# A change to a kernel

A Trainium2 kernel in raw Bass for eight cores. Each change is traced through the code before it is run; then its result is given, and at the end why.

## The inputs

From the reference program:

~~~python
D_MODEL = 1024
BATCH = 1
SEQ = 2048
DEPTH = 2
DEC_BATCH = 8
DEC_SEQ = 8
PAST_LEN = 8192
PAGE_SIZE = 128
SB_HEADS = 8
SB_HEAD_DIM = 64
SB_WIDTH = SB_HEADS * SB_HEAD_DIM
SB_BLOCK = 128
SB_BIAS_INIT = -6.0
GDN_HEADS = 4
GDN_DK = 128
GDN_DV = 128
GDN_QK_WIDTH = GDN_HEADS * GDN_DK
GDN_V_WIDTH = GDN_HEADS * GDN_DV
GDN_QKV_WIDTH = 2 * GDN_QK_WIDTH + GDN_V_WIDTH
GDN_CONV = 4
GDN_CHUNK = 64
SC_WIDTH = D_MODEL
SC_CONV = 3
AB_IN_COLS = 4 * SB_WIDTH + GDN_QKV_WIDTH + GDN_V_WIDTH + 2 * GDN_HEADS
AB_MIX_WIDTH = SB_WIDTH + GDN_V_WIDTH
L_AB = (DEPTH + 1) // 2
L_C = DEPTH // 2
NORM_EPS = 1e-6
kernel_name = "stickbreak_gdn_shortconv_hybrid_step"
_drawn_inputs = setup_inputs
def setup_inputs(seed: int = 0) -> dict:
    key = jax.random.key(seed)
    ks = jax.random.split(key, 24)
    f32 = jnp.float32
    n_pages = PAST_LEN // PAGE_SIZE
    n_used = DEC_BATCH * n_pages
    n_pool = n_used + max(1, n_used // 4)
    page_table = jax.random.permutation(ks[0], n_pool)[:n_used].reshape(DEC_BATCH, n_pages).astype(jnp.int32)
    dt = jnp.exp(jax.random.uniform(ks[1], (L_AB, GDN_HEADS), f32, np.log(1e-3), np.log(1e-1)))
    return {
        "x_prompt": jax.random.normal(ks[2], (BATCH, SEQ, D_MODEL), f32),
        "x_sample": jax.random.normal(ks[3], (DEC_BATCH, DEC_SEQ, D_MODEL), f32),
        "cache_sb_k": jax.random.normal(ks[4], (L_AB, n_pool, PAGE_SIZE, SB_HEADS, SB_HEAD_DIM), f32),
        "cache_sb_v": jax.random.normal(ks[5], (L_AB, n_pool, PAGE_SIZE, SB_HEADS, SB_HEAD_DIM), f32),
        "state_gdn": jax.random.normal(ks[6], (L_AB, DEC_BATCH, GDN_HEADS, GDN_DK, GDN_DV), f32) * GDN_DK ** -0.5,
        "state_gdn_conv": jax.random.normal(ks[7], (L_AB, DEC_BATCH, GDN_CONV - 1, GDN_QKV_WIDTH), f32),
        "state_sconv": jax.random.normal(ks[8], (L_C, DEC_BATCH, SC_CONV - 1, SC_WIDTH), f32),
        "page_table": page_table,
        "norm_w": 1.0 + 0.02 * jax.random.normal(ks[9], (DEPTH, D_MODEL), f32),
        "ab_w_in": jax.random.normal(ks[10], (L_AB, D_MODEL, AB_IN_COLS), f32) * D_MODEL ** -0.5,
        "ab_sb_bias": SB_BIAS_INIT + 0.5 * jax.random.normal(ks[19], (L_AB, SB_HEADS), f32),
        "ab_conv_w": jax.random.normal(ks[11], (L_AB, GDN_CONV, GDN_QKV_WIDTH), f32) * GDN_CONV ** -0.5,
        "ab_a_log": jnp.log(jax.random.uniform(ks[12], (L_AB, GDN_HEADS), f32, 1.0, 16.0)),
        "ab_dt_bias": dt + jnp.log(-jnp.expm1(-dt)),
        "ab_out_norm_w": 1.0 + 0.02 * jax.random.normal(ks[13], (L_AB, GDN_DV), f32),
        "ab_w_out": jax.random.normal(ks[14], (L_AB, AB_MIX_WIDTH, D_MODEL), f32) * AB_MIX_WIDTH ** -0.5,
        "sc_w_in": jax.random.normal(ks[15], (L_C, D_MODEL, 4 * SC_WIDTH), f32) * D_MODEL ** -0.5,
        "sc_conv_w": jax.random.normal(ks[16], (L_C, SC_CONV, SC_WIDTH), f32) * SC_CONV ** -0.5,
        "sc_w_out": jax.random.normal(ks[17], (L_C, SC_WIDTH, D_MODEL), f32) * SC_WIDTH ** -0.5,
        "final_norm_w": 1.0 + 0.02 * jax.random.normal(ks[18], (D_MODEL,), f32),
    }
def setup_inputs(seed=0):
    import zlib
    import numpy as np
    out = dict(_drawn_inputs(seed))
    spreads = {}
    factors = {'ab_sb_bias': 36.608,
     'ab_out_norm_w': 5.01,
     'final_norm_w': 8.407,
     'cache_sb_k': 8.0,
     'cache_sb_v': 8.0}
    for name, (base, spread) in spreads.items():
        noise = np.random.default_rng([zlib.crc32(name.encode()), seed]).standard_normal(out[name].shape)
        drawn = base * np.exp(spread * noise) if base else spread * noise
        out[name] = jnp.asarray(drawn.astype(out[name].dtype))
    for name, factor in factors.items():
        out[name] = (out[name] * factor).astype(out[name].dtype)
    return out
~~~

## The kernel

This version passes the check below. Parts that the changes do not touch are left out, as marked.

~~~python
from contextlib import ExitStack
import numpy as np
import concourse.bass as bass
from concourse import mybir
F32 = mybir.dt.float32
F32R = mybir.dt.float32r
I32 = mybir.dt.int32
ACT = mybir.ActivationFunctionType
ALU = mybir.AluOpType
P = 128
D = 1024
KC = D // P
NCORE = 8
SEQ = 2048
OWN = SEQ // NCORE
TS = 8
HALO = 8
T = SEQ + TS
WIN0 = SEQ - OWN - HALO
WQ = OWN + HALO
WIN = WQ + TS
EPS = 1e-6
SBH, SBD = 8, 64
SBW = SBH * SBD
GH = 4
PAGE = 128
NPAGE = 64
# ... lines 28 to 33 left out
Q0, Z0, GZ0 = 0, 4, 8
# ... lines 35 to 43 left out
    def sb(self, name, shape, dt=F32):
        return self.ctx.enter_context(self.nc.sbuf_tensor(f"{self.name}_{name}", shape, dt))
    def psum(self, name, shape):
        return self.ctx.enter_context(self.nc.psum_tensor(f"{self.name}_{name}", shape, F32))
    def sem(self, name):
        self.sems.append(self.nc.alloc_semaphore(f"{self.name}_{name}"))
        return self.sems[-1]
# ... lines 51 to 54 left out
def norm_and_rows(nc, name, src, w_dram, w_rows_dram, const_dram, xh, xl, consts, dst, stored):
    NX, NB, NRAW, LAG = 4, 6, 4, 3
# ... lines 57 to 60 left out
    W = widths[-1]
# ... lines 62 to 75 left out
        acc = st.psum("acc", [P, NB, 512])
        w_in, const_set, consts_in = st.sem("w_in"), st.sem("const_set"), st.sem("consts_in")
# ... lines 78 to 80 left out
        squared, summed, rstd_set, scaled = (st.sem(s) for s in ("squared", "summed", "rstd_set", "scaled"))
# ... lines 82 to 214 left out
        mm = pe.matmul(out, w_lo(c), x_hi(c), start=False, stop=(c == KC - 1))
    return mm
class Weights:
    def __init__(self, st, w_dram, raws, splits, used):
        self.nc, self.w_dram, self.raws, self.splits, self.used = st.nc, w_dram, raws, splits, used
# ... lines 220 to 225 left out
    def load(self, sp, n):
        if n >= self.raws:
            sp.wait_ge(self.ready, n - self.raws + 1)
        sp.dma_start(self.raw[:, n % self.raws], self.w_dram[n]).then_inc(self.loaded[n % self.raws], 16)
    def round(self, eng, n):
# ... lines 231 to 233 left out
        copy = eng.copy if eng is self.nc.scalar else eng.tensor_copy
        copy(self.hi[:, n % self.splits], self.raw[:, n % self.raws]).then_inc(self.rounded, 1)
    def subtract(self, eng, n):
# ... lines 237 to 239 left out
    def product(self, pe, out, n, xh, xl, cols, x_split=None):
# ... lines 241 to 243 left out
def project(nc, name, w_dram, plan, xh, xl, stored):
    NB, RAWS, SPLITS = 6, 3, 3
# ... lines 246 to 249 left out
    with Stage(nc, name) as st:
# ... lines 251 to 253 left out
        acc = st.psum("acc", [P, NB, 512])
# ... lines 255 to 257 left out
        def work(eng, mine, copy, done, split):
            for n in range(SPLITS):
                split(eng, n)
            for n in range(len(plan)):
                for k, (m, g) in enumerate(items):
# ... lines 263 to 267 left out
                    at = g.start - plan[n][0][0].start
# ... lines 269 to 299 left out
def convolve(dve, parts, w, taps):
    for i in range(taps):
        for y, x in parts:
            v = x[:, i:i + y.shape[-1]]
            if i == 0:
                ins = dve.tensor_scalar(y, v, w[:, 0:1], None, ALU.mult)
            else:
                ins = dve.scalar_tensor_tensor(y, v, w[:, i:i + 1], y, ALU.mult, ALU.add)
        if i < taps - 1:
            dve.drain()
    return ins
GDN_PLAN = [x for h in range(GH) for x in ((h, OWN_WINDOW, P ** -0.5), (GH + h, CTX, 1.0), (2 * GH + h, CTX, None))]
def project_gdn(nc, name, w_dram, par_dram, xh, xl, kv_dst, q_dst, tail_dram, tail_stored):
    H = GDN_TAPS - 1
    NPAR = H + GDN_TAPS
    N, NB = len(GDN_PLAN), 6
    items = [(n, g) for n, (_, groups, _) in enumerate(GDN_PLAN) for g in groups]
    first_item = [min(k for k, (m, _) in enumerate(items) if m == n) for n in range(N)] + [len(items)]
    cols = [slice(g[0].start, g[-1].stop) for _, g, _ in GDN_PLAN]
    width = [c.stop - c.start for c in cols]
    normed_blocks = [n for n in range(N) if GDN_PLAN[n][2] is not None]
    sum_groups = {n: [slice(a, min(a + GW, width[n])) for a in range(0, width[n], GW)] for n in normed_blocks}
    sums_before = {n: sum(len(sum_groups[m]) for m in normed_blocks if m < n) for n in normed_blocks}
    with Stage(nc, name) as st:
# ... lines 324 to 330 left out
        par = st.sb("par", [P, N, NPAR])
        tail = st.sb("tail", [P, N, 2 * H])
        ones, eps = st.sb("ones", [P, P]), st.sb("eps", [P, 1])
        acc = st.psum("acc", [P, NB, 512])
        ss = st.psum("ss", [P, 2, 512])
        const_set, par_in = st.sem("const_set"), st.sem("par_in")
        convolved, activated = st.sem("convolved"), st.sem("activated")
        squared, summed, logs = st.sem("squared"), st.sem("summed"), st.sem("logs")
        rstd_set, normed = st.sem("rstd_set"), st.sem("normed")
        tail_out = st.sem("tail_out")
        stored = [st.sem(f"stored{b}") for b in range(2)]
        block = st.block()
        def to(n):
            part, h = divmod(GDN_PLAN[n][0], GH)
            return kv_dst[(2 * h + part - 1) * P:(2 * h + part) * P] if part else q_dst[h * P:(h + 1) * P]
        @block.sync
        def _(sp):
            sp.dma_start(par[:], par_dram).then_inc(par_in, 16)
            for n in range(N):
                w.load(sp, n)
            sp.wait_ge(tail_out, N)
# ... lines 352 to 354 left out
        def _(pool):
            for n in range(N):
                w.subtract(pool, n)
        @block.tensor
        def _(pe):
            pe.wait_ge(const_set, 2)
            def sums(n):
                pe.wait_ge(squared, normed_blocks.index(n) + 1)
                for m, g in enumerate(sum_groups[n]):
                    k = sums_before[n] + m
                    if k >= 2:
                        pe.wait_ge(logs, k - 1)
                    pe.matmul(ss[:, k % 2, 0:g.stop - g.start], ones[:], sq[:, g],
                              start=True, stop=True).then_inc(summed, 1)
            for n in range(N):
                pe.wait_ge(w.ready, n + 1)
                for k in range(first_item[n], first_item[n + 1]):
                    if k >= NB:
                        pe.wait_ge(copied, k - NB + 1)
                    g = items[k][1]
                    w.product(pe, acc[:, k % NB, 0:g.stop - g.start], n, xh, xl, g).then_inc(product, 1)
# ... lines 376 to 378 left out
        def _(act):
            act.wait_ge(const_set, 2)
            def roots(n):
# ... lines 382 to 384 left out
                for m, g in enumerate(sum_groups[n]):
                    k = sums_before[n] + m
                    act.wait_ge(summed, k + 1)
                    nc.scalar.activation(rstd[:, g], ss[:, k % 2, 0:g.stop - g.start], ACT.Ln,
                                         bias=eps[:, 0:1]).then_inc(logs, 1)
                act.wait_ge(logs, sums_before[n] + len(sum_groups[n]))
                nc.scalar.activation(rstd[:, 0:width[n]], rstd[:, 0:width[n]], ACT.Exp, scale=-0.5).then_inc(rstd_set, 1)
            def store_normed(n):
                act.wait_ge(normed, normed_blocks.index(n) + 1)
                act.dma_start(to(n), y[:, n % 2, 0:width[n]]).then_inc(stored[n % 2], 16)
            for n in range(2):
                w.round(act, n)
            for n in range(N):
# ... lines 398 to 400 left out
                for k in range(first_item[n], first_item[n + 1]):
                    act.wait_ge(product, k + 1)
                    g = items[k][1]
                    at = H + g.start - cols[n].start
                    nc.scalar.copy(x[:, at:at + g.stop - g.start], acc[:, k % NB, 0:g.stop - g.start]).then_inc(copied, 1)
                if n + 2 < N:
# ... lines 407 to 412 left out
                if n in normed_blocks:
                    i = normed_blocks.index(n)
                    if i:
                        act.wait_ge(summed, sums_before[n])
                    nc.scalar.activation(sq[:, 0:width[n]], y_n, ACT.Square).then_inc(squared, 1)
                else:
                    act.dma_start(to(n), y_n).then_inc(stored[b], 16)
                if n - 1 in normed_blocks:
                    store_normed(n - 1)
            for b in range(2):
                act.wait_ge(stored[b], 16 * ((N + 1 - b) // 2))
        @block.vector
        def _(dve):
            dve.memset(ones[:], 1.0).then_inc(const_set, 1)
            dve.memset(eps[:], EPS).then_inc(const_set, 1)
            dve.memset(x[:, 0:H], 0.0)
            dve.wait_ge(par_in, 16)
            def scale(n):
                dve.wait_ge(rstd_set, normed_blocks.index(n) + 1)
                y_n = y[:, n % 2, 0:width[n]]
                dve.scalar_tensor_tensor(y_n, y_n, GDN_PLAN[n][2], rstd[:, 0:width[n]], ALU.mult, ALU.mult
                                         ).then_inc(normed, 1)
            for n in range(N):
                prompt = width[n] - TS
                y_n, taps = y[:, n % 2], par[:, n, H:]
                early = GDN_PLAN[n][1][-1].start - cols[n].start
                dve.tensor_copy(xs[:, 0:H], par[:, n, 0:H])
                if n >= 2:
                    dve.wait_ge(stored[n % 2], n // 2 * 16)
                if early:
                    dve.wait_ge(copied, first_item[n + 1] - 1)
                    convolve(dve, [(y_n[:, 0:early], x[:, 0:H + early])], taps, GDN_TAPS)
                dve.wait_ge(copied, first_item[n + 1])
                dve.tensor_copy(xs[:, H:], x[:, H + prompt:H + prompt + TS])
                dve.drain()
                dve.tensor_copy(tail[:, n, 0:H], x[:, prompt:prompt + H])
                dve.tensor_copy(tail[:, n, H:], xs[:, TS:]).then_inc(tail_out, 1)
                convolve(dve, [(y_n[:, early:prompt], x[:, early:H + prompt]), (y_n[:, prompt:prompt + TS], xs)],
                         taps, GDN_TAPS).then_inc(convolved, 1)
                if n - 1 in normed_blocks:
                    scale(n - 1)
                dve.drain()
def constants():
    k, q = np.arange(P)[:, None], np.arange(P)[None, :]
# ... lines 457 to 462 stand in the diff
        later=-1e30 * (k > q),
        from_here=1e30 * (q >= k),
# ... lines 465 to 746 stand in the diff
def page_rows():
    return np.repeat(np.arange(P, dtype=np.int32)[:, None], NPAGE, 1)
def sample_attention(nc, name, k_dram, vb_dram, win_dram, bias_dram, bias_rows_dram, pages_dram, page_rows_dram,
                     pool_dram, consts, heads_dram, mix):
    NP = 8
    NX = NPAGE // NP
    HQ = SBH * TS
    NC = SBH // 2
    C2 = 2 * TS
    W = NP * HQ
    assert W == 512
    with Stage(nc, name) as st:
        kvp = st.sb("kvp", [P, 3, NP, NC * PAGE + SBW])
        kp, vp = kvp[:, :, :, 0:NC * PAGE], kvp[:, :, :, NC * PAGE:]
        v_hi, v_lo = (st.sb(s, [P, 2, NP, SBW], F32R) for s in ("v_hi", "v_lo"))
        pages, row, index = (st.sb(s, [P, NPAGE], I32) for s in ("pages", "row", "index"))
        qn, kn, zn = (st.sb(s, [P, NC, TS]) for s in ("qn", "kn", "zn"))
        qb = st.sb("qb", [P, NC, HQ])
        vn = st.sb("vn", [TS, SBW])
        heads = st.sb("heads", [2 * HQ, SBW])
        pick = st.sb("pick", [2 * HQ, TS])
        bias = st.sb("bias", [1, SBH])
        bias_rows = st.sb("bias_rows", [HQ, 1])
        zb = st.sb("zb", [HQ, NP * PAGE])
        bias_row = st.sb("bias_row", [1, SBH, TS])
        ones_row = st.sb("ones_row", [1, P])
        ident, suffix, earlier, masked = (consts[s] for s in ("ident", "suffix", "earlier", "not_earlier"))
        minus = st.sb("minus", [P, P])
        mask_new = st.sb("mask_new", [TS, HQ])
        t, sp, acc, a = (st.sb(s, [P, 2, W]) for s in ("t", "sp", "acc", "a"))
        a_pair = st.sb("a_pair", [P, 2, NP, 2, HQ], F32R)
        carry_in = st.sb("carry_in", [P, HQ])
        total = st.sb("total", [2 * HQ, SBW])
        o = st.sb("o", [P, NC, TS])
        z = st.psum("z", [P, 2, 512])
        out = st.psum("out", [P, 2, 512])
        zq = st.psum("zq", [HQ, 2, 512])
        picked = st.psum("picked", [P, 512])
        table_in, proj_in, bias_in = st.sem("table_in"), st.sem("proj_in"), st.sem("bias_in")
        indexed, late_in = st.sem("indexed"), st.sem("late_in")
        page_in = [[st.sem(f"page_in{b}{half}") for half in range(2)] for b in range(3)]
        ready, total_set, masked_out, head_picked = (st.sem(s) for s in (
            "ready", "total_set", "masked_out", "head_picked"))
        new_scores, new_abs, new_exp, new_logs, new_plus, new_carried, new_weights, new_used, new_done = (
            st.sem(f"new_{s}") for s in ("scores", "abs", "exp", "logs", "plus", "carried", "weights", "used", "done"))
        scores, biased, z_turned = st.sem("scores"), st.sem("biased"), st.sem("z_turned")
        absolute, shrunk, logs = st.sem("absolute"), st.sem("shrunk"), st.sem("logs")
        v_rounded, v_split = st.sem("v_rounded"), st.sem("v_split")
        plus, summed, carried = st.sem("plus"), st.sem("summed"), st.sem("carried")
        exps, weights, used, added = (st.sem(s) for s in ("exps", "weights", "used", "added"))
        stored = st.sem("stored")
        block = st.block()
        @block.sync
        def _(sp_):
            sp_.dma_start(pages[:], pages_dram).then_inc(table_in, 16)
            sp_.dma_start(row[:], page_rows_dram).then_inc(table_in, 16)
            for dst, src in ((qn, win_dram[Q0 * P:(Q0 + NC) * P, WQ:]), (kn, k_dram[:, SEQ:])):
                sp_.dma_start(dst[:], by_chunk(src)).then_inc(proj_in, 16)
            sp_.dma_start(zn[:], by_chunk(win_dram[Z0 * P:(Z0 + NC) * P, WQ:])).then_inc(late_in, 16)
            for part in range(2):
                rows = slice(part * HQ, (part + 1) * HQ)
                sp_.dma_start(heads[rows], heads_dram[:, 0:SBW]).then_inc(late_in, 16)
                sp_.dma_start(pick[rows], heads_dram[:, SBW:]).then_inc(late_in, 16)
            sp_.wait_ge(new_done, 1)
            sp_.dma_start(by_chunk(mix[0:SBW, WQ:]), o[:]).then_inc(stored, 16)
            sp_.wait_ge(stored, 16)
        @block.gpsimd
        def _(pool):
            pool.wait_ge(indexed, 1)
            for x in range(NX):
                b = x % 3
                if x >= 3:
                    pool.wait_ge(scores, x - 2)
                    pool.wait_ge(v_split, x - 2)
                for p in range(NP):
                    at = index[:, x * NP + p:x * NP + p + 1]
                    pool.indirect_dma_start(kvp[:, b, p], None, pool_dram, bass.IndirectOffsetOnAxis(ap=at, axis=0)
                                            ).then_inc(page_in[b][p // (NP // 2)], 16)
        @block.tensor
        def _(pe):
            pe.wait_ge(proj_in, 16 * 3)
            pe.wait_ge(ready, 1)
            pe.matmul(z[0:TS, 0, 0:HQ], ones_row[:, 0:TS], bias_row[:].rearrange("a h q -> a (h q)"), start=True,
                      stop=False, skip_group_check=True)
            for c in range(NC):
                mm = pe.matmul(z[0:TS, 0, c * C2:(c + 1) * C2], kn[:, c], qb[:, c, c * C2:(c + 1) * C2],
                               start=False, stop=True, skip_group_check=True)
            mm.then_inc(new_scores, 1)
            pe.wait_ge(new_plus, 1)
            pe.matmul(z[0:TS, 0, 0:HQ], suffix[0:TS, 0:TS], sp[0:TS, 0, 0:HQ], start=False, stop=True,
                      skip_group_check=True)
            pe.matmul(z[0:TS, 0, 0:HQ], ident[0:TS, 0:TS], mask_new[:], start=False, stop=True,
                      skip_group_check=True).then_inc(new_carried, 1)
            pe.wait_ge(new_weights, 1)
            pe.matmul(out[0:HQ, 0], a[0:TS, 0, 0:HQ], vn[:], start=True, stop=True).then_inc(new_used, 1)
            def score(x, half):
                b = x % 3
                if x and half == 0:
                    pe.wait_ge(biased, x)
                pe.wait_ge(page_in[b][half], (x // 3 + 1) * 16 * (NP // 2))
                for c in range(NC):
                    keys = kp[:, b].rearrange("d p (c k) -> d p c k", c=NC)[:, half * (NP // 2):(half + 1) * (NP // 2), c]
                    mm = pe.matmul(zq[:, half].rearrange("r (p k) -> r p k", k=PAGE), qb[:, c], keys,
                                   start=(c == 0), stop=(c == NC - 1))
                if half:
                    mm.then_inc(scores, 1)
            def turn(x):
                b = x % 2
                pe.wait_ge(biased, x + 1)
                if x >= 2:
                    pe.wait_ge(exps, x - 1)
                for p in range(NP):
                    mm = pe.matmul(z[:, b, p * HQ:(p + 1) * HQ], zb[:, p * PAGE:(p + 1) * PAGE],
                                   ident[0:HQ, 0:HQ], is_transpose=True, start=(p == 0), stop=True,
                                   skip_group_check=True)
                mm.then_inc(z_turned, 1)
            def carry(x):
                b = x % 2
                pe.wait_ge(plus, x + 1)
                pe.matmul(z[:, b], suffix[:], sp[:, b], start=False, stop=True, skip_group_check=True)
                pe.wait_ge(summed, x + 1)
                pe.matmul(z[:, b], minus[:], acc[:, b], start=False, stop=True,
                          skip_group_check=True).then_inc(carried, 1)
            def apply(x, half):
                b = x % 2
                if half == 0:
                    pe.wait_ge(v_split, x + 1)
                    pe.wait_ge(weights, x + 1)
                    if x >= 2:
                        pe.wait_ge(added, x - 1)
                    else:
                        pe.wait_ge(total_set, 1)
                for p in range(half * (NP // 2), (half + 1) * (NP // 2)):
                    pe.matmul(out[:, b], a_pair[:, b, p].rearrange("k a r -> k (a r)"), v_hi[:, b, p],
                              start=(p == 0), stop=False, skip_group_check=True)
                    mm = pe.matmul(out[0:HQ, b], a_pair[:, b, p, 0], v_lo[:, b, p],
                                   start=False, stop=(p == NP - 1), skip_group_check=True)
                if half:
                    mm.then_inc(used, 1)
# ... lines 886 to 905 left out
        def _(act):
            act.dma_start(vn[:], vb_dram[SEQ:, 0:SBW]).then_inc(proj_in, 16)
            act.dma_start(bias[:], bias_dram).then_inc(bias_in, 16)
# ... lines 909 to 921 left out
            def add_bias(x):
# ... lines 923 to 925 left out
                nc.scalar.activation(zb[:].rearrange("r (a k) -> r a k", a=2), zq[:], ACT.Identity,
                                     bias=bias_rows[:, 0:1]).then_inc(biased, 1)
# ... lines 928 to 1043 left out
BLK = 32
PER = P // BLK
HALF = P // 2
def gdn(nc, name, kv_dram, q_dram, vb_dram, win_dram, rate_dram, out_w_dram, consts, same_block_dram, state_dram, mix,
# ... lines 1048 to 1054 left out
    NGROUP = NCH // GROUP
    ORDER = [SAMPLE, *range(NCH)]
# ... lines 1057 to 1060 left out
    before = lambda j, n=1: ORDER[ORDER.index(j) - n] if ORDER.index(j) >= n else None
    out_before = lambda j: outs[outs.index(j) - 1] if outs.index(j) else None
    STEPS = [("decay", ORDER[0])]
# ... lines 1064 to 1076 left out
    R = ("old0", "old1", "v_new0", "v_new1", "update0", "update1")
# ... lines 1078 to 1083 left out
    blocks, solved, solved_t = (nc.dram_tensor(f"{name}_{s}", (NGROUP * P, BLK * BLK), F32, kind="Internal").ap()
# ... lines 1085 to 1088 left out
        rows = m[j * H * PER:(j + 1) * H * PER].rearrange("(h d) (i c) -> d i h c", d=PER, c=BLK)
# ... lines 1090 to 1093 left out
    with Stage(nc, name) as st:
# ... lines 1095 to 1098 left out
        q, gate, o, qk = (mat(s, 4) for s in ("q", "gate", "o", "qk"))
# ... lines 1100 to 1105 left out
        ones, eps = st.sb("ones", [P, P]), st.sb("eps", [P, 1])
        ident_r = st.sb("ident_r", [P, P], F32R)
        from_here, later = (st.sb(s, [P, H, P], F32R) for s in ("from_here", "later"))
# ... lines 1109 to 1123 left out
        L, M = ([st.psum(f"{s}{n}", [P, H, P]) for n in range(2)] for s in "LM")
        key_in, kv_in = ([st.sem(f"{s}{b}") for b in range(5)] for s in ("key_in", "kv_in"))
        q_in, gate_in = ([st.sem(f"{s}{b}") for b in range(4)] for s in ("q_in", "gate_in"))
        const_in, ba_in, state_in, const_set = (st.sem(s) for s in ("const_in", "ba_in", "state_in", "const_set"))
        zeros_set, cleared = st.sem("zeros_set"), st.sem("cleared")
# ... lines 1129 to 1137 left out
        stored = st.sem("stored")
# ... lines 1139 to 1142 left out
        keys = lambda j: kv[:, slot(j), 0:2 * H:2]
# ... lines 1144 to 1489 left out
            dve.tensor_copy(ident_r[:], consts["ident"][:])
            dve.tensor_copy(from_here[:], four(consts["from_here"][:]))
            dve.tensor_copy(later[:], four(consts["later"][:]))
# ... lines 1493 to 1511 left out
                dve.tensor_scalar(s[:, NCH], s[:, NCH], consts["upto"][:, TS - 1:TS], None, ALU.mult)
# ... lines 1513 to 1602 left out
    NB = 6
# ... lines 1604 to 1609 left out
        mix, h0, h1, h2, xn, sq = (full(s) for s in ("mix", "h0", "h1", "h2", "xn", "sq"))
# ... lines 1611 to 1620 left out
        acc = st.psum("acc", [P, NB, 512])
        ss = st.psum("ss", [P, 2, 512])
        const_set, params_in, mix_in, h0_in = (st.sem(s) for s in ("const_set", "params_in", "mix_in", "h0_in"))
        mix_rounded, mix_split = st.sem("mix_rounded"), st.sem("mix_split")
        added, squared, summed, rstd_log, rstd_set = (st.sem(s) for s in (
            "added", "squared", "summed", "rstd_log", "rstd_set"))
        scaled, xn_rounded, xn_split = st.sem("scaled"), st.sem("xn_rounded"), st.sem("xn_split")
        u_out, gb_out, gz_out, cu_out = (st.sem(s) for s in ("u_out", "gb_out", "gz_out", "cu_out"))
        gated, y_rounded, y_split, tail_out = (st.sem(s) for s in ("gated", "y_rounded", "y_split", "tail_out"))
# ... lines 1630 to 1749 left out
            def scale(i):
                dve.wait_ge(rstd_set, i + 1)
                for c in range(KC):
                    dve.scalar_tensor_tensor(xn[:, c], (h1, h2)[i][:, c], norm_w[:, i, c:c + 1], rstd[:, i],
                                             ALU.mult, ALU.mult).then_inc(scaled, 1)
# ... lines 1755 to 1794 left out
def hybrid_step(nc, i, o, tmp):
    k_stored, vb_stored = ([nc.alloc_semaphore(f"{s}_stored{b}") for b in range(2)] for s in ("k", "vb"))
    tail_stored, states_stored, y_stored = (nc.alloc_semaphore(f"{s}_stored") for s in ("tail", "states", "y"))
    with nc.sbuf_tensor("consts", [P, len(CONST), P], F32) as held:
        consts = {s: held[:, n] for n, s in enumerate(CONST)}
# ... lines 1800 to 1820 left out
    both = np.concatenate([past, taps]).reshape(len(past) + len(taps), -1, P)
# ... lines 1822 to 1869 left out
    dram = lambda n, s, dt, kind: nc.dram_tensor(n, s, dt, kind=kind).ap()
# ... lines 1871 to 1878 left out
        both = np.concatenate([v[:OWN] for v in m])[None], np.stack([v[OWN:] for v in m])
# ... lines 1880 to 1883 left out
        half = m.shape[1] // 2
# ... lines 1885 to 1889 left out
    sp, ss = tails("tail_sc", list(range(KC)))
    return (y_p, y_s, k_p, v_p, k_s, v_s, c(results[-1]["new_state"][0])[None, None],
            np.stack([r["new_state"][1] for r in results])[None], gp, gs, sp, ss)
~~~

## The check

Each version is built for the chip and then run in the instruction-level simulator with its race detector on. The run must end, and the outputs must be finite and agree with the reference within bounds. A version can fail by a data race, a semaphore race, a deadlock, NaN or inf, wrong values, a read of memory that it has not written, or a refusal by the build. The simulator fills memory that was never written with NaN and refuses most reads of bytes that still belong to an earlier tile.

## Change 1, to the kernel above

~~~diff
--- before.py
+++ after.py
@@ -457,6 +457,7 @@
     mats = dict(
         ident=k == q,
         suffix=-1.0 * (k >= q),
+        suffix0=-1.0 * ((k >= q) | (k == 0)),
         earlier=k < q,
         not_earlier=-1e30 * (k >= q),
         upto=k <= q,
@@ -465,282 +466,228 @@
     )
     assert list(mats) == CONST
     return np.stack([m.astype(np.float32) for m in mats.values()], 1)
-CONST = ["ident", "suffix", "earlier", "not_earlier", "upto", "later", "from_here"]
+CONST = ["ident", "suffix", "suffix0", "earlier", "not_earlier", "upto", "later", "from_here"]
 def join_halves():
     k, c = np.arange(P)[:, None], np.arange(P // 2)[None, :]
     return -1.0 * (k // 32 == 1 - c // 32).astype(np.float32)
 def prompt_attention(nc, name, k_dram, vb_dram, win_dram, bias_dram, consts, mix):
-    DB = SBD + 2
-    NPAIR, NB, PARTS = SBH // 2, SEQ // P, 4
+    NPAIR, KB = SBH // 2, P - 1
+    NFULL = (SEQ - 1) // KB
+    REST = SEQ - 1 - NFULL * KB
+    NB = NFULL + 1
+    PART = 4
     N = NPAIR * NB
+    STEPS = [(i, b) for g in range(0, NPAIR, 2) for b in reversed(range(NB)) for i in (g, g + 1)]
     with Stage(nc, name) as st:
-        q_raw = st.sb("q_raw", [P, 2, WQ])
-        k_raw = st.sb("k_raw", [P, 2, SEQ])
-        v = st.sb("v", [P, 2, NB, P])
-        gate = st.sb("gate", [P, 2, WQ])
-        k_pair = st.sb("k_pair", [P, 4, SEQ], F32R)
-        k_high = st.sb("k_high", [DB, 4, SEQ], F32R)
-        q_twice = st.sb("q_twice", [P, 4, WQ], F32R)
-        q_low = st.sb("q_low", [DB, 4, WQ], F32R)
-        bias, bias_lo, bias_pair = (st.sb(s, [DB, SBH]) for s in ("bias", "bias_lo", "bias_pair"))
-        bias_hi = st.sb("bias_hi", [DB, SBH], F32R)
-        ones = st.sb("ones", [DB, WQ])
-        ident, suffix, earlier, masked = (consts[s] for s in ("ident", "suffix", "earlier", "not_earlier"))
-        minus = st.sb("minus", [P, P])
-        t, sp, acc, a = (st.sb(s, [P, n, 2, WQ]) for s, n in (("t", 2), ("sp", 3), ("acc", 3), ("a", 4)))
-        o = st.sb("o", [P, 2, WQ])
+        q_raw, q = (st.sb(s, [P, NPAIR, WQ]) for s in ("q_raw", "q"))
+        k = st.sb("k", [P, NPAIR, NB, P])
+        v = st.sb("v", [P, NPAIR, NB, P])
+        gate, o = (st.sb(s, [P, NPAIR, WQ]) for s in ("gate", "o"))
+        bias, bias_lo, bias_pair = (st.sb(s, [P, SBH]) for s in ("bias", "bias_lo", "bias_pair"))
+        bias_hi = st.sb("bias_hi", [P, SBH], F32R)
+        bias_rows = st.sb("bias_rows", [P, NPAIR, WQ], F32R)
+        ones = st.sb("ones", [P, WQ])
+        is_key = st.sb("is_key", [P, P], F32R)
+        ident, suffix, earlier, masked = (consts[s] for s in ("ident", "suffix0", "earlier", "not_earlier"))
+        total = st.sb("total", [1, 2, 2, WQ])
+        t, sp, a = (st.sb(s, [P, n, 2, WQ]) for s, n in (("t", 2), ("sp", 3), ("a", 3)))
         z = st.psum("z", [P, 3, 2, 512])
-        out = st.psum("out", [P, 512])
-        bias_in, const_set = st.sem("bias_in"), st.sem("const_set")
-        q_in, k_first_in, k_in = (st.sem(s) for s in ("q_in", "k_first_in", "k_in"))
-        v_in = [st.sem(f"v_in{b}") for b in range(2)]
-        gate_in = [st.sem(f"gate_in{b}") for b in range(2)]
-        q_rounded, k_rounded, k_high_set = (st.sem(s) for s in ("q_rounded", "k_rounded", "k_high_set"))
-        q_split, k_split = (st.sem(s) for s in ("q_split", "k_split"))
-        scores, absolute, shrunk, logs = (st.sem(s) for s in ("scores", "absolute", "shrunk", "logs"))
-        plus, summed, carried, weights = (st.sem(s) for s in ("plus", "summed", "carried", "weights"))
-        used, gated = (st.sem(s) for s in ("used", "gated"))
-        stored = [st.sem(f"stored{b}") for b in range(2)]
+        out = st.psum("out", [P, 2, 512])
+        bias_in, const_set, zeros_set = st.sem("bias_in"), st.sem("const_set"), st.sem("zeros_set")
+        q_in, gate_in = ([st.sem(f"{s}{i}") for i in range(NPAIR)] for s in ("q_in", "gate_in"))
+        k_in, v_in = ([[st.sem(f"{s}{i}{n}") for n in range(2)] for i in range(NPAIR)] for s in ("k_in", "v_in"))
+        q_scaled, scores, exps, logs = (st.sem(s) for s in ("q_scaled", "scores", "exps", "logs"))
+        totals, plus, carried, weights = (st.sem(s) for s in ("totals", "plus", "carried", "weights"))
+        used, gated, stored = st.sem("used"), st.sem("gated"), st.sem("stored")
         block = st.block()
+        FIRST = NFULL - PART
         def where(s):
-            i, kb = s // NB, NB - 1 - s % NB
-            at = kb * P - WIN0
-            c, d = max(0, at), max(0, at + P)
-            return i, kb, c, d, c - at
-        NEXT = [[("k", n, h)] for n in range(PARTS) for h in range(2)] + [[("q",)]]
-        FIRST_NEXT = 4
-        HIGH_AT = {FIRST_NEXT + 1 + m + m // 2: (m // 2, m % 2) for m in range(2 * PARTS)}
-        columns = lambda n: slice((PARTS - 1 - n) * SEQ // PARTS, (PARTS - n) * SEQ // PARTS)
-        new_part = lambda s: (s % (NB // PARTS) == 0, s % NB // (NB // PARTS))
-        def prepared(s):
-            i, at = divmod(s, NB)
-            if i == 0 and at + 1 < PARTS:
-                return [(0, ("k", at + 1, 0)), (0, ("k", at + 1, 1))]
-            return [(i + 1, what) for what in NEXT[at - FIRST_NEXT]] if i + 1 < NPAIR and 0 <= at - FIRST_NEXT < len(NEXT) else []
-        def high_copied(s):
-            i, at = divmod(s, NB)
-            if i == 0 and at + 1 < PARTS:
-                return [(0, at + 1, 0), (0, at + 1, 1)]
-            return [(i + 1, *HIGH_AT[at])] if i + 1 < NPAIR and at in HIGH_AT else []
-        AT_START = [(0, ("q",)), (0, ("k", 0, 0)), (0, ("k", 0, 1)), (0, ("high", 0, 0)), (0, ("high", 0, 1))]
-        nth_key = lambda i, n, h: (i * PARTS + n) * 2 + h + 1
-        def pair_rows(dram, i):
-            return dram[i * P:(i + 1) * P].rearrange("(h d) t -> d h t", d=SBD)
-        def load_keys(eng, i, cols, done):
-            for half in range(2):
-                eng.dma_start(k_raw[half * SBD:(half + 1) * SBD, :, cols], pair_rows(k_dram, i)[:, :, cols]
-                              ).then_inc(done, 16)
+            i, b = STEPS[s]
+            at = b * KB - WIN0
+            c, d = max(0, at + 1) // 2 * 2, min(WQ, max(0, at + KB))
+            return i, b, (P if b < NFULL else REST + 1), c, d, c - at + 1
+        totals_by = lambda s: sum(b < NFULL for _, b in STEPS[:s])
+        def load_keys(eng, i, late):
+            rows = slice(i * P, (i + 1) * P)
+            if late:
+                eng.dma_start(k[:, i, NFULL, 1:REST + 1], k_dram[rows, NFULL * KB:SEQ - 1]).then_inc(k_in[i][0], 16)
+            blocks = slice(FIRST, NFULL) if late else slice(0, FIRST)
+            eng.dma_start(k[:, i, blocks, 1:], k_dram[rows, blocks.start * KB:blocks.stop * KB].rearrange("d (b k) -> d b k", k=KB)
+                          ).then_inc(k_in[i][int(not late)], 16)
+        def load_values(eng, i, late):
+            cols = slice(i * P, (i + 1) * P)
+            if late:
+                eng.dma_start(v[1:REST + 1, i, NFULL], vb_dram[NFULL * KB:SEQ - 1, cols]).then_inc(v_in[i][0], 16)
+            blocks = slice(FIRST, NFULL) if late else slice(0, FIRST)
+            eng.dma_start(v[1:, i, blocks], vb_dram[blocks.start * KB:blocks.stop * KB, cols].rearrange("(b k) d -> k b d", k=KB)
+                          ).then_inc(v_in[i][int(not late)], 16)
         @block.sync
         def _(sync):
-            def load(i):
-                if i:
-                    sync.wait_ge(k_split, i * 2 * PARTS)
-                    load_keys(sync, i, slice(0, SEQ), k_in)
-                    sync.wait_ge(q_split, i * 2)
-                for half in range(2):
-                    sync.dma_start(q_raw[half * SBD:(half + 1) * SBD], pair_rows(win_dram[Q0 * P:], i)[:, :, 0:WQ]
-                                   ).then_inc(q_in, 16)
-                if i == 0:
-                    for row in range(2):
-                        sync.dma_start(bias[SBD + row:SBD + row + 1], bias_dram).then_inc(bias_in, 16)
-                sync.dma_start(v[:, i % 2], vb_dram[0:SEQ, i * P:(i + 1) * P].rearrange("(b k) d -> k b d", k=P)
-                               ).then_inc(v_in[i % 2], 16)
-            def load_gates(i):
-                sync.dma_start(gate[:, i % 2], win_dram[(Z0 + i) * P:(Z0 + i + 1) * P, 0:WQ]).then_inc(gate_in[i % 2], 16)
+            sync.dma_start(q_raw[:, 0], win_dram[Q0 * P:(Q0 + 1) * P, 0:WQ]).then_inc(q_in[0], 16)
+            load_keys(sync, 0, True)
+            for row in (0, 1, SBD, SBD + 1):
+                sync.dma_start(bias[row:row + 1], bias_dram).then_inc(bias_in, 16)
+            load_values(sync, 0, True)
             for i in range(2):
-                load(i)
-                load_gates(i)
+                load_keys(sync, i, False)
+                load_values(sync, i, False)
+            for i in range(NPAIR):
+                if i >= 2:
+                    sync.dma_start(q_raw[:, i], win_dram[(Q0 + i) * P:(Q0 + i + 1) * P, 0:WQ]).then_inc(q_in[i], 16)
+                sync.dma_start(gate[:, i], win_dram[(Z0 + i) * P:(Z0 + i + 1) * P, 0:WQ]).then_inc(gate_in[i], 16)
+            for late in (True, False):
+                for i in range(2, NPAIR):
+                    load_keys(sync, i, late)
+                    load_values(sync, i, late)
             for i in range(NPAIR):
                 sync.wait_ge(gated, i + 1)
-                sync.dma_start(mix[i * P:(i + 1) * P, 0:WQ], o[:, i % 2]).then_inc(stored[i % 2], 16)
-                if i + 2 < NPAIR:
-                    load(i + 2)
-                    load_gates(i + 2)
-            for b in range(2):
-                sync.wait_ge(stored[b], 16 * NPAIR // 2)
+                sync.dma_start(mix[i * P:(i + 1) * P, 0:WQ], o[:, i]).then_inc(stored, 16)
+            sync.wait_ge(stored, 16 * NPAIR)
         @block.gpsimd
         def _(pool):
-            def add_up(s):
-                _, _, c, d, _ = where(s)
-                pool.wait_ge(plus, s + 1)
-                if s >= 2:
-                    pool.wait_ge(carried, s - 1)
-                if s >= 1:
-                    pool.wait_ge(summed, s)
-                if d > c:
-                    ins = pool.tensor_copy(acc[:, s % 3, :, c:d], sp[:, s % 3, :, c:d])
-                if d < WQ:
-                    ins = pool.tensor_tensor(acc[:, s % 3, :, d:], acc[:, (s - 1) % 3, :, d:], sp[:, s % 3, :, d:], ALU.add)
-                ins.then_inc(summed, 1)
-            def copy_high(i, n, h):
-                pool.wait_ge(k_rounded, nth_key(i, n, h))
-                b = (i % 2) * 2 + h
-                pool.tensor_copy(k_high[0:SBD, b, columns(n)], k_pair[0:SBD, b, columns(n)].bitcast(F32)
-                                 ).then_inc(k_high_set, 1)
-            pool.memset(k_high[SBD:DB, :, 0:columns(0).start].bitcast(F32), 1.0)
+            pool.memset(k[:, :, :, 0:1], 0.0)
+            pool.memset(v[0:1], 0.0)
+            pool.memset(total[:], 0.0)
             pool.drain()
-            for s in range(N):
-                add_up(s)
-                for what in high_copied(s):
-                    copy_high(*what)
+            pool.sem_inc(zeros_set, 1)
         @block.tensor
         def _(pe):
             pe.wait_ge(const_set, 1)
+            pe.wait_ge(zeros_set, 1)
+            head = [slice(h * SBD, (h + 1) * SBD) for h in range(2)]
             def score(s):
-                i, kb, c, _, _ = where(s)
-                new, n = new_part(s)
-                if s % NB == 0:
-                    pe.wait_ge(q_split, i * 2 + 2)
-                if new:
-                    pe.wait_ge(k_split, nth_key(i, n, 1))
-                    pe.wait_ge(k_high_set, nth_key(i, n, 1))
+                i, b, rows, c, _, _ = where(s)
+                pe.wait_ge(q_scaled, i + 1)
+                if b == NFULL:
+                    pe.wait_ge(k_in[i][0], 32)
+                if b == FIRST - 1:
+                    pe.wait_ge(k_in[i][1], 16)
                 if s >= 3:
                     pe.wait_ge(weights, s - 2)
-                keys = slice(kb * P, (kb + 1) * P)
+                    pe.wait_ge(totals, totals_by(s))
                 for h in range(2):
-                    b = (i % 2) * 2 + h
-                    pe.matmul(z[:, s % 3, h, c:WQ], k_pair[:, b, keys], q_twice[:, b, c:], start=True, stop=False)
-                    mm = pe.matmul(z[:, s % 3, h, c:WQ], k_high[:, b, keys], q_low[:, b, c:], start=False, stop=True)
+                    pe.matmul(z[0:rows, s % 3, h, c:WQ], k[head[h], i, b, 0:rows], q[head[h], i, c:], start=True, stop=False)
+                for h in range(2):
+                    mm = pe.matmul(z[0:rows, s % 3, h, c:WQ], is_key[head[h], 0:rows], bias_rows[head[h], i, c:],
+                                   start=False, stop=True)
                 mm.then_inc(scores, 1)
             def carry(s):
-                _, _, c, d, m = where(s)
+                _, _, rows, c, d, m = where(s)
                 pe.wait_ge(plus, s + 1)
                 for h in range(2):
-                    mm = pe.matmul(z[:, s % 3, h, c:WQ], suffix[:], sp[:, s % 3, h, c:], start=False, stop=True,
-                                   skip_group_check=True)
+                    mm = pe.matmul(z[0:rows, s % 3, h, c:WQ], suffix[0:rows, 0:rows], sp[0:rows, s % 3, h, c:], start=False,
+                                   stop=True, skip_group_check=True)
                     if d > c:
-                        mm = pe.matmul(z[:, s % 3, h, c:d], ident[:], masked[:, m:m + d - c], start=False, stop=True,
-                                       skip_group_check=True)
-                    if d < WQ:
-                        pe.wait_ge(summed, s)
-                        mm = pe.matmul(z[:, s % 3, h, d:WQ], minus[:], acc[:, (s - 1) % 3, h, d:], start=False,
-                                       stop=True, skip_group_check=True)
+                        mm = pe.matmul(z[0:rows, s % 3, h, c:d], ident[0:rows, 0:rows], masked[0:rows, m:m + d - c],
+                                       start=False, stop=True, skip_group_check=True)
                 mm.then_inc(carried, 1)
             def apply(s):
-                i, kb, c, _, _ = where(s)
-                first, last = s % NB == 0, s % NB == NB - 1
-                if first:
-                    pe.wait_ge(v_in[i % 2], 16 * (i // 2 + 1))
-                if first and i:
-                    pe.wait_ge(gated, i)
+                i, b, rows, c, _, _ = where(s)
+                if b == NFULL:
+                    pe.wait_ge(v_in[i][0], 32)
+                    if i >= 2:
+                        pe.wait_ge(gated, i - 1)
+                if b == FIRST - 1:
+                    pe.wait_ge(v_in[i][1], 16)
                 pe.wait_ge(weights, s + 1)
                 for h in range(2):
-                    vs = slice(h * SBD, (h + 1) * SBD)
-                    mm = pe.matmul(out[vs, c:WQ], v[:, i % 2, kb, vs], a[:, s % 4, h, c:], start=first, stop=last,
-                                   skip_group_check=True)
+                    mm = pe.matmul(out[head[h], i % 2, c:WQ], v[0:rows, i, b, head[h]], a[0:rows, s % 3, h, c:],
+                                   start=(b == NFULL), stop=(b == 0), skip_group_check=True)
                 mm.then_inc(used, 1)
-            for s in range(N + 3):
+            for s in range(N + 2):
                 if s < N:
                     score(s)
-                if s >= 3:
-                    apply(s - 3)
+                if s >= 2:
+                    apply(s - 2)
                 if 1 <= s < N + 1:
                     carry(s - 1)
         @block.scalar
         def _(act):
-            load_keys(act, 0, columns(0), k_first_in)
-            load_keys(act, 0, slice(0, columns(0).start), k_in)
+            act.dma_start(q_raw[:, 1], win_dram[(Q0 + 1) * P:(Q0 + 2) * P, 0:WQ]).then_inc(q_in[1], 16)
+            load_keys(act, 1, True)
+            load_values(act, 1, True)
             nc.scalar.preload_act_table_set("natural_log_exp_and_others")
-            def prepare(i, what, n=None, h=None):
-                if what == "q":
-                    for h in range(2):
-                        act.wait_ge(q_in, i * 32 + 32)
-                        if i >= 2:
-                            act.wait_ge(used, (i - 1) * NB)
-                        nc.scalar.mul(q_twice[:, (i % 2) * 2 + h], q_raw[:, h], SBD ** -0.5).then_inc(q_rounded, 1)
-                if what == "k":
-                    act.wait_ge(*((k_first_in, 32) if (i, n) == (0, 0) else (k_in, i * 32 + 32)))
-                    if i >= 2:
-                        act.wait_ge(used, (i - 1) * NB)
-                    nc.scalar.copy(k_pair[:, (i % 2) * 2 + h, columns(n)], k_raw[:, h, columns(n)]).then_inc(k_rounded, 1)
-                if what == "high":
-                    b = (i % 2) * 2 + h
-                    act.wait_ge(k_rounded, nth_key(i, n, h))
-                    nc.scalar.copy(k_high[0:SBD, b, columns(n)], k_pair[0:SBD, b, columns(n)].bitcast(F32)
-                                   ).then_inc(k_high_set, 1)
             def weigh(s):
-                _, _, c, _, _ = where(s)
+                _, _, rows, c, _, _ = where(s)
                 act.wait_ge(carried, s + 1)
-                if s >= 4:
-                    act.wait_ge(used, s - 3)
-                nc.scalar.activation(a[:, s % 4, :, c:], z[:, s % 3, :, c:WQ], ACT.Exp).then_inc(weights, 1)
-            for i, what in AT_START:
-                prepare(i, *what)
+                if s >= 3:
+                    act.wait_ge(used, s - 2)
+                nc.scalar.activation(a[0:rows, s % 3, :, c:], z[0:rows, s % 3, :, c:WQ], ACT.Exp).then_inc(weights, 1)
             for s in range(N + 1):
                 if s < N:
-                    _, _, c, _, _ = where(s)
-                    t_s = t[:, s % 2, :, c:]
+                    _, _, rows, c, _, _ = where(s)
+                    t_s = t[0:rows, s % 2, :, c:]
                     act.wait_ge(scores, s + 1)
                     if s >= 2:
                         act.wait_ge(plus, s - 1)
-                    nc.scalar.activation(t_s, z[:, s % 3, :, c:WQ], ACT.Abs).then_inc(absolute, 1)
-                    act.wait_ge(absolute, s + 1)
-                    nc.scalar.activation(t_s, t_s, ACT.Exp, scale=-1.0).then_inc(shrunk, 1)
-                    act.wait_ge(shrunk, s + 1)
+                    nc.scalar.activation(t_s, z[0:rows, s % 3, :, c:WQ], ACT.Exp).then_inc(exps, 1)
+                    act.wait_ge(exps, s + 1)
                     nc.scalar.activation(t_s, t_s, ACT.Ln, bias=1.0).then_inc(logs, 1)
-                    for i, what in prepared(s):
-                        prepare(i, *what)
                 if s >= 1:
                     weigh(s - 1)
         @block.vector
         def _(dve):
-            r = slice(SBD, DB)
-            dve.memset(minus[:], -1.0)
-            dve.memset(ones[r], 1.0)
-            dve.memset(k_high[r, :, columns(0)].bitcast(F32), 1.0)
-            dve.wait_ge(bias_in, 32)
-            dve.tensor_copy(bias_hi[r], bias[r])
+            dve.memset(bias_rows[:].bitcast(F32), 0.0)
+            dve.memset(is_key[:].bitcast(F32), 0.0)
+            dve.memset(ones[:], 1.0)
             dve.drain()
-            dve.tensor_tensor(bias_lo[r], bias[r], bias_hi[r].bitcast(F32), ALU.subtract)
-            dve.drain()
-            dve.tensor_scalar(bias_lo[r], bias_lo[r], ident[r, SBD + 1:SBD + 2], None, ALU.mult)
-            dve.drain()
-            dve.scalar_tensor_tensor(bias_pair[r], bias_hi[r].bitcast(F32), ident[r, SBD:SBD + 1], bias_lo[r],
-                                     ALU.mult, ALU.add)
+            dve.wait_ge(bias_in, 64)
+            for at in (0, SBD):
+                r = slice(at, at + 2)
+                dve.tensor_copy(bias_hi[r], bias[r])
+                dve.tensor_copy(is_key[r, 1:], ones[r, 0:KB])
+                dve.drain()
+                dve.tensor_tensor(bias_lo[r], bias[r], bias_hi[r].bitcast(F32), ALU.subtract)
+                dve.drain()
+                dve.tensor_scalar(bias_lo[r], bias_lo[r], ident[r, at + 1:at + 2], None, ALU.mult)
+                dve.drain()
+                dve.scalar_tensor_tensor(bias_pair[r], bias_hi[r].bitcast(F32), ident[r, at:at + 1], bias_lo[r], ALU.mult, ALU.add)
+                dve.drain()
+                for i in range(NPAIR):
+                    h = 2 * i + at // SBD
+                    dve.tensor_scalar(bias_rows[r, i], ones[r], bias_pair[r, h:h + 1], None, ALU.mult)
             dve.drain()
             dve.sem_inc(const_set, 1)
-            def prepare(i, what, n=None, h=None):
-                if what == "q":
-                    for h in range(2):
-                        b = (i % 2) * 2 + h
-                        dve.wait_ge(q_rounded, i * 2 + h + 1)
-                        dve.scalar_tensor_tensor(q_low[0:SBD, b], q_raw[0:SBD, h], SBD ** -0.5,
-                                                 q_twice[0:SBD, b].bitcast(F32), ALU.mult, ALU.subtract)
-                        dve.tensor_scalar(q_low[r, b], ones[r], bias_pair[r, i * 2 + h:i * 2 + h + 1], None,
-                                          ALU.mult)
-                        dve.drain()
-                        dve.sem_inc(q_split, 1)
-                if what == "k":
-                    low = k_pair[SBD:P, (i % 2) * 2 + h, columns(n)]
-                    dve.wait_ge(k_rounded, nth_key(i, n, h))
-                    dve.tensor_tensor(low, k_raw[SBD:P, h, columns(n)], low.bitcast(F32), ALU.subtract).then_inc(k_split, 1)
+            def scale(i):
+                dve.wait_ge(q_in[i], 16)
+                dve.tensor_scalar(q[:, i], q_raw[:, i], SBD ** -0.5, None, ALU.mult).then_inc(q_scaled, 1)
             def gate_pair(i):
-                dve.wait_ge(used, (i + 1) * NB)
-                dve.wait_ge(gate_in[i % 2], i // 2 * 16 + 16)
-                if i >= 2:
-                    dve.wait_ge(stored[i % 2], i // 2 * 16)
-                dve.tensor_tensor(o[:, i % 2], out[:, 0:WQ], gate[:, i % 2], ALU.mult).then_inc(gated, 1)
-            for i, what in AT_START:
-                prepare(i, *what)
-            for s in range(N + 4):
-                if s >= NB + 3 and (s - 3) % NB == 0:
-                    gate_pair((s - 3) // NB - 1)
-                if s < N:
-                    _, _, c, d, m = where(s)
-                    sp_s = sp[:, s % 3, :, c:]
-                    dve.wait_ge(logs, s + 1)
-                    if s >= 3:
-                        dve.wait_ge(summed, s - 2)
-                        dve.wait_ge(carried, s - 2)
-                    ins = dve.scalar_tensor_tensor(sp_s, z[:, s % 3, :, c:WQ], 0.0, t[:, s % 2, :, c:], ALU.max, ALU.add)
-                    if d > c:
-                        dve.drain()
-                        ins = dve.tensor_tensor(sp[:, s % 3, :, c:d], sp[:, s % 3, :, c:d],
-                                                earlier[:, m:m + d - c].rearrange("p (h c) -> p h c", h=1)
-                                                .to_broadcast([P, 2, d - c]), ALU.mult)
-                    ins.then_inc(plus, 1)
-                    for i, what in prepared(s):
-                        prepare(i, *what)
+                dve.wait_ge(used, N // 2 * (i // 2) + 2 * NB - 1 + i % 2)
+                dve.wait_ge(gate_in[i], 16)
+                dve.tensor_tensor(o[:, i], out[:, i % 2, 0:WQ], gate[:, i], ALU.mult).then_inc(gated, 1)
+            scale(0)
+            scale(1)
+            dve.wait_ge(zeros_set, 1)
+            for s in range(N):
+                i, b, rows, c, d, m = where(s)
+                if s == NB:
+                    scale(2)
+                    scale(3)
+                sum_s = total[:, i % 2]
+                if b < NFULL:
+                    _, _, _, c_last, _, _ = where(s - 2)
+                    dve.wait_ge(carried, s - 1)
+                    dve.tensor_scalar(sum_s[:, :, c_last:], z[0:1, (s - 2) % 3, :, c_last:WQ], -1.0, None, ALU.mult
+                                      ).then_inc(totals, 1)
+                elif i >= 2:
+                    dve.memset(sum_s, 0.0)
+                sp_s = sp[0:rows, s % 3, :, c:]
+                dve.wait_ge(logs, s + 1)
+                if s >= 3:
+                    dve.wait_ge(carried, s - 2)
+                dve.scalar_tensor_tensor(sp_s, t[0:rows, s % 2, :, c:], 25.0, z[0:rows, s % 3, :, c:WQ], ALU.min, ALU.max)
+                dve.drain()
+                if d > c:
+                    dve.tensor_tensor(sp[0:rows, s % 3, :, c:d], sp[0:rows, s % 3, :, c:d],
+                                      earlier[0:rows, m:m + d - c].rearrange("p (h c) -> p h c", h=1)
+                                      .to_broadcast([rows, 2, d - c]), ALU.mult)
+                    dve.drain()
+                dve.tensor_copy(sp[0:1, s % 3, :, c:], sum_s[:, :, c:]).then_inc(plus, 1)
+                if s == N // 2 + 1:
+                    gate_pair(0)
+                    gate_pair(1)
+            gate_pair(2)
+            gate_pair(3)
 def head_constants():
     r = np.arange(SBH * TS)[:, None]
     return np.concatenate([r // TS == np.arange(SBW)[None] // SBD, r % TS == np.arange(TS)[None]], 1).astype(np.float32)
~~~

### Trace

1. The hunks, in order.
 - `constants()` and `CONST` gain `suffix0` at the same place; the held constants grow by 512 B per partition.
 - The setup of `prompt_attention` changes: blocks of 127 keys, row 0 kept for a running total, new SBUF tensors, `z` on 6 banks and `out` on 2, a new `STEPS` order.
 - sync and scalar loads: `k_in`, `v_in`, `q_in`, `gate_in` per pair, each buffer filled once.
 - gpsimd: only three memsets, then `zeros_set`.
 - tensor: fp32 scores at K=64, an F32R bias product, `suffix0` carry, `apply` two steps late.
 - scalar: Exp and Ln in place of Abs, Exp, Ln.
 - vector: bias rows, `scale`, `total` taken from PSUM row 0, softplus, `gate_pair`.

2. Constants. `assert list(mats) == CONST` holds, with `suffix0` third in both. Sample attention is the tight printed stage: kvp 98304, v_hi/v_lo 65536, a_pair 8192, t/sp/acc/a 16384, zb 4096, qb 1024, vn, heads and total 6144, and about 3140 in small tensors, which makes 202820. Adding 4096 of constants gives 206916 against about 212,800. The printed tensors fit. The gdn sum cannot be formed.

3. Space in the changed stage: k and v 69632, q_raw, q, gate and o 16896, bias_rows 4224, t, sp and a 16896, total 4224, ones and is_key 1568, or about 113.5 KB. The removed set was near 140 KB. PSUM is 3*2 + 2 = 8 banks, exactly full.

4. Geometry. NFULL = 2047//127 = 16, REST = 15, NB = 17, N = 68, WIN0 = 1784.
 - b=16: at=248, c=248, d=264, m=1, rows 16, mask columns 1:17.
 - b=15: at=121, c=122, d=248, m=2, mask columns 2:128.
 - b=14: at=-6, c=0, d=121, m=7, columns 7:128.
 - b=13: at=-133, d=0, no mask.
 
 Row r is key at+r-1, and column c' uses q=c'-at+1, so `k >= q` masks keys at or after the query. Key 2047 has no later query. Row 0 is masked only at q=0, and m never falls below 1.

5. Does the total recur correctly? Column 0 of k is zeroed, and `is_key[r, 1:]` leaves column 0 at zero, so z row 0 starts at 0. `suffix0` column 0 sums every row, so it ends at minus (old total + block sum). `sum_s` takes that times -1.0 from step s-2. In `STEPS`, s-2 is the same pair with b+1. Columns c to c_last are 0 from pool's memset, or from `dve.memset(sum_s, 0.0)` for pairs 2 and 3. Other rows get -sp[0] through `k == 0`. The value row 0 of v is zero, so its weight adds nothing.

6. Who writes each new operand? The k column 0, v row 0 and total come from pool, which drains before `sem_inc(zeros_set, 1)`; PE and DVE both wait for it. Block 16 is read only at `0:rows` = 16, which the memset plus `1:REST + 1` cover. `k_in[i][0]` and `v_in[i][0]` receive two DMAs and are waited at 32; index 1 receives one and is waited at 16 at b=11, before blocks 11 to 0. No intermediate count is used.

7. Bias rows. `bias_rows` and `is_key` are zeroed, drained, then rows 0,1 and 64,65 are set. `ident[r, at]` picks hi in the first row and `ident[r, at + 1]` picks lo in the second, with drains between dependent operations. The head is 2*i + at//64. The operands in those rows start in one quadrant. `bias_in` is 4*16 = 64. A drain precedes `const_set`.

8. Softplus range. The bias is near -220, so Exp gives 0, Ln(1) gives 0, and `min 25, max z` gives 0. A moderate z gives ln(1+e^z); above 25, max takes z or 25 within rounding. `t` comes from SBUF and `z` is the only PSUM tensor.

9. Slots. The sp slot s%3 waits `carried, s - 2`, so carry(s-3) is done. The t slot s%2 waits `plus, s - 1`. The a slot s%3 waits `used, s - 2`, so apply(s-3) is done. Can score(s+1) overwrite bank (s-2)%3 before both readers finish? It waits `weights, s - 1`, which covers the weigh of s-2, and `totals, totals_by(s + 1)`, which counts step s's row read. At a b=16 step no such read exists. Closed.

10. Same bank, two readers: weigh(s-2) on ACT and the row-0 `tensor_scalar` on DVE at step s are both released by `carried, s - 1`. At s=2 both wait carried 1. ACT issues its read after Ln of step 1, and DVE after plus of step 1 with its drains, so nothing orders the two reads. The PSUM page of the Trainium skill says read against read on one bank × quadrant collides on the chip. No bytes change, so it is no data race by contents; whether the detector counts read pairs is not shown. This stays open as a risk.

11. DVE ordering. `scalar_tensor_tensor`, drain, optional mask, drain, then row-0 copy with `plus`: the total written earlier in the step is drained before the copy. The next write of that total is two steps later, behind drains.

12. Row tiles. Head 0 uses K rows 0-63 into bank 2*(s%3), head 1 rows 64-127 into the next bank; the bias products keep the same pairing. Carry at K=128 or 16 waits for `plus`, so no two row tiles meet in a bank. In `out`, the b=16 start clears each head's own quadrants; later wider columns find clear bits and overwrite, then add.

13. Deadlock? PE iteration s issues score(s), apply(s-2), carry(s-1). score(s) needs totals of step s-1, which need carry(s-3), issued in iteration s-2. `gate_pair(0)` after step 35 needs used 33 and `gate_pair(1)` needs 34 (apply(33), iteration 35). DVE step 35 needs score(35), also iteration 35. apply(34) in iteration 36 needs gated 1, already reachable; apply(35) needs gated 2. The last two need used 67 and 68. `scale(2)` at step 17 precedes score(34). No cycle.

14. Outputs. `stored` counts four DMAs and is waited at 64, and each `o[:, i]` is written once. The DRAM ordering from earlier stages lies in left-out lines.

15. Weighing. Arithmetic, slots, initialisation and progress all close. The riskiest new access is the DVE read of z row 0; its overwrite is closed by `pe.wait_ge(totals, totals_by(s))`. The open point is its overlap with ACT's read of the same bank, a fault only if read pairs count. The forecast is a pass, with a PSUM bank conflict as the leading alternative.

Verdict before the run: it passes the check (chance of passing: 70 in 100).

### Result

The version failed with a data race.

~~~text
PsumBankConflict: PSUM bank conflict (core 0): Activation READ(pattn_z) and the earlier DVE READ(pattn_z) both use PSUM bank 0, partitions 0-31, and nothing orders them: the earlier instruction is DVE instruction #416 and engine Activation is only synchronized with DVE instructions through #412.
Prior Instruction I-6175 : DVE TensorScalarPtr wait:S[pattn_carried]>=1 out=[dt.float32@pattn_total_set+248:[[1056, 1], [264, 2], [1, 16]]] in=[dt.float32@pattn_z_set+248:[[3072, 1], [512, 2], [1, 16]], -1] op0=AluOpType.mult reverse0=False op1=AluOpType.bypass reverse1=False apply_transpose=False is_tensor_scalar_addr=False is_scalar_tensor_tensor=False is_tensor_tensor_scan=False negate_second_output=False  update:S[pattn_totals]++1
Current Instruction I-5592 : ACT Activation wait:S[pattn_carried]>=1 out=[dt.float32@pattn_a_set+248:[[1584, 16], [264, 2], [1, 16]]] in=[dt.float32@pattn_z_set+248:[[3072, 16], [512, 2], [1, 16]], 0, 1, 0] func=ActivationFunctionType.Exp  update:S[pattn_weights]++1
~~~

## Trying a fix

Step 10 found this. At s=2, DVE #416 (I-6175) and ACT's Exp (I-5592) both wait only for `pattn_carried` >= 1 and read bank 0, partitions 0-31; ACT knows DVE through #412. DVE's new row-0 read must wait for `weights` to reach s - 1.

~~~diff
--- before.py
+++ after.py
@@ -668,4 +668,5 @@
                     _, _, _, c_last, _, _ = where(s - 2)
                     dve.wait_ge(carried, s - 1)
+                    dve.wait_ge(weights, s - 1)
                     dve.tensor_scalar(sum_s[:, :, c_last:], z[0:1, (s - 2) % 3, :, c_last:WQ], -1.0, None, ALU.mult
                                       ).then_inc(totals, 1)
~~~

Count s - 1 means weigh(s-2) has finished, so its read precedes DVE's; `score(s + 1)` still waits for both readers. No cycle is added: ACT issues weigh(s-2) before Ln of step s, for which DVE already waits in that step. All increments of `weights` come from ACT in order, and no space changes. The remaining risk is a second fault that this one hid, in the later gate handover or the values. Chance of passing: 83 in 100.

The patched version passed the check.

The run confirms that the added wait clears the conflict; the patched version was not run on a chip. It cures the fault and keeps the change, giving up only the overlap of DVE's row-0 read with the Exp of `weigh(s - 2)`. The try's "must wait for `weights`" is too strong: `weigh` could wait for `totals` instead. `dve.wait_ge(carried, s - 1)` is now implied. No other printed place needs the mend.

## Why change 1 failed

Two engines on one PSUM bank × quadrant at the same time conflict, reads against reads included, as the Trainium skill's PSUM page states. Before the change, `plus` and `carried` stood between DVE's only read of `z` and ACT's last. The change gave DVE a second read, released by the same count of `carried` as `weigh(s - 2)` on ACT, with no wait between the two. On a chip, that page measured overlapping ScalarE and VectorE reads raising `PSUM_COLLISION`, status 1004, mostly with wrong data.

The trace in hindsight. Step 10 went wrong in its weighing, not in its facts. It found the pair and the shared `carried, s - 1`, and said that nothing orders the two reads. It then wrote "No bytes change, so it is no data race by contents" and left open whether read pairs count. The check's list does not name a PSUM bank conflict, but the page that the step cited says that read against read collides on the chip. An unordered pair of that kind had to be treated as a fault, whether or not any bytes change. Step 15 repeated the error by making the fault conditional and forecasting a pass at 70.

Step 9 is sound but answers another question: `weights` and `totals` hold PE's overwrite behind both readers and say nothing about one reader against the other. Step 13 holds too, and the patched version adds no cycle to it.

To carry over. When a change adds a read or a write of a PSUM slot, list every other engine's access to that bank × quadrant and find a wait, or a chain of waits, between each pair, reads included; a semaphore count that releases two engines does not by itself order them with each other.
